# Two conditioned residual layers: gated convolution, windowed attention, and multi-scale pooling

A Trainium2 kernel in Tile, and a series of changes to it. Each change is traced through the code, then its result is given.

The kernel normalises nine 128-token tiles, modulates and transposes them into `h0`, and runs a list of weight items (`p_ab`, `p_v`, `p_qk`, `p_gb`, `p_ga`, attention, output projections, then the second layer). Each weight unit is loaded into a `raw` tile and split into a high and a low float32r part in `whi` and `wlo`; a product with these is three matmuls for each `k`, accumulated in one PSUM bank. `ensure` loads and splits items ahead of use, while convolution work in `streams` and modulation strips in `adq` are issued between the chains. Most long-lived data lie in 24 arena slots, S0 to S23, with one buffer each, so a new tile of a tag waits until every reader of the old one is done. Data dependencies and slot releases order the engines; inside `tc.manual_schedule(engines={E.PE, E.Activation, E.DVE})` those three also keep the written order.

## The inputs

The reference program's inputs, by name, type and shape:

~~~text
x_prompt: float32 [1, 128, 1024]
x_sample: float32 [1, 1024, 1024]
cache_k_0: float32 [1, 128, 8, 64]
cache_v_0: float32 [1, 128, 8, 64]
c: float32 [1, 1024]
c_ctx: float32 [1024]
norm_g_0: float32 [1024]
w_ada_0: float32 [1024, 3072]
b_ada_0: float32 [3072]
w_in_0: float32 [1024, 3584]
conv_w_0: float32 [31, 512]
conv_b_0: float32 [512]
conv_ln_g_0: float32 [512]
conv_ln_b_0: float32 [512]
q_norm_0: float32 [64]
k_norm_0: float32 [64]
rpb_0: float32 [8, 15, 31]
w_out_0: float32 [1024, 1024]
norm_g_1: float32 [1024]
w_ada_1: float32 [1024, 3072]
b_ada_1: float32 [3072]
w_in_1: float32 [1024, 2048]
pool_w_1: float32 [4, 256, 256]
pool_scale_1: float32 [1024]
w_out_1: float32 [1024, 1024]
~~~

## The kernel

This version passes the check below. Parts that the changes do not touch are left out, as marked.

~~~python
from collections import deque
from contextlib import ExitStack
import numpy as np
import concourse.bass as bass
import concourse.tile as tile
from concourse import mybir
from concourse.masks import make_identity
F32 = mybir.dt.float32
F32R = mybir.dt.float32r
AF = mybir.ActivationFunctionType
ALU = mybir.AluOpType
AX = mybir.AxisListType
P = 128
EPS = 1e-6
NEG = -1e30
D = 1024
G = 384
SLOT = 1536
WUNIT = 1024
V_C, V_CC, V_NG, V_BA, V_CB, V_LG, V_LB, V_PS, V_QN, V_KN = 0, 8, (16, 48), (24, 56), 80, 84, 88, 92, 100, 101
CB = (0, 8, 24, 32)
JT = (0, 1, 1, 2)
RS = ((0, 0, 0, 0, 0, 1, 2, 3), (4, 5, 6, 7, 8, 8, 8, 8))
DR0 = ((7, 6, 5, 4, 3, 3, 3, 3), (3, 3, 3, 3, 3, 2, 1, 0))
def body(tc, A, O):
    nc = tc.nc
    with ExitStack() as ctx:
        const = ctx.enter_context(tc.tile_pool(name="const", bufs=1))
        wp = ctx.enter_context(tc.tile_pool(name="wp", bufs=2))
        arena = ctx.enter_context(tc.tile_pool(name="arena", bufs=1))
        tmpp = ctx.enter_context(tc.tile_pool(name="tmpp", bufs=5))
        smp = ctx.enter_context(tc.tile_pool(name="smp", bufs=8))
        psp = ctx.enter_context(tc.tile_pool(name="psp", bufs=1, space=bass.MemoryType.PSUM))
        _body(tc, nc, A, O, const, wp, arena, tmpp, smp, psp)
def _body(tc, nc, A, O, const, wp, arena, tmpp, smp, psp):
    ve, se, gp, te, sy = nc.vector, nc.scalar, nc.gpsimd, nc.tensor, nc.sync
    uid = [0]
    def nm(s):
        uid[0] += 1
        return f"{s}_{uid[0]}"
    def slot(i, dtype=F32, name="s"):
        return arena.tile([P, SLOT], dtype, tag=f"S{i}", bufs=1, name=nm(name))
    def bank(tag):
        return psp.tile([P, 512], F32, tag=tag, bufs={"mm": 4, "tp": 2, "cv": 2}[tag], name=nm(tag))
    def tmp(name="t"):
        return tmpp.tile([P, 512], F32, tag="t", name=nm(name))
    def small(n=16, name="sm"):
        t = smp.tile([P, 16], F32, tag="sm", name=nm(name))
        return t[:, :n]
    def gr_tile(dtype=F32):
        return const.tile([P, 2048], dtype, tag="gr", name=nm("gr"))
    gr = gr_tile()
    def gtile(i):
        return gr[:, i * 512 : (i + 1) * 512]
    def f(ap):
        return ap.bitcast(F32)
    ident = const.tile([P, P], F32, name="ident")
    make_identity(nc, ident)
    mhalf = const.tile([P, 16], F32, name="mhalf")
    gp.memset(mhalf, -0.5)
    corr = {}
    for w in (2, 4, 8, 16):
        t = const.tile([P, w], F32, name=f"corr{w}")
        for i in range(w // 2):
            gp.memset(t[:, i : i + 1], float(w) / (w // 2 + i))
        for i in range(w // 2 - 1):
            gp.memset(t[:, w // 2 + i : w // 2 + i + 1], float(w) / (w - 1 - i))
        corr[w] = t
    rows = tmp("rows")
    for r0, src, n in (
        (V_C, A["c"][0], 8), (V_CC, A["c_ctx"], 8), (V_NG[0], A["norm_g_0"], 8), (V_BA[0], A["b_ada_0"], 24),
    ):
        (se if r0 == V_CC else sy).dma_start(rows[r0 : r0 + n, :P], src.rearrange("(r p) -> r p", p=P))
    XS = (12, 13, 14, 15, 17, 19, 23, 16, 12)
    def x_src(t):
        return A["x_prompt"][0] if t == 8 else A["x_sample"][0, t * P : (t + 1) * P, :]
    xt = {}
    def load_x(t):
        xt[t] = slot(XS[t], name="x")[:, :D]
        last["x"] = sy.dma_start(xt[t], x_src(t)).ins
    def rstd_of(ss, n, scale, width=1):
        r = small(width, "rstd")
        gp.tensor_scalar(r, ss, scale, EPS, ALU.mult, ALU.add)
        gp.tensor_tensor(r, r, mhalf[:, :width], ALU.pow)
        return r
    normal = set()
    def norm_x(t):
        if t in normal:
            return
        normal.add(t)
        if t not in xt:
            load_x(t)
        ss = small(1, "ss")
        se.activation(gr[:, :D], xt[t], AF.Square, accum_out=ss)
        r = rstd_of(ss, D, 1.0 / D)
        ve.tensor_scalar(xt[t], xt[t], r, None, ALU.mult)
    last = {}
    for t in range(3):
        load_x(t)
    NV, NV0 = 102, 48
    V = const.tile([P, NV], F32, name="V")
    vps = bank("tp")
    te.transpose(out=vps[:, :NV0], in_=rows[:NV0, :P], identity=ident[:NV0, :NV0])
    ve.tensor_copy(V[:, :NV0], vps[:, :NV0])
    th0 = small(16, "thc")
    se.activation(th0, V[:, :16], AF.Tanh, scale=0.5)
    cu = small(16, "cu")
    ve.scalar_tensor_tensor(cu, th0, 1.0, V[:, :16], ALU.add, ALU.mult)
    sc = const.tile([P, 8, 2], F32, name="sc")
    ve.tensor_scalar(sc.rearrange("p k c -> p c k"), cu.rearrange("p (c k) -> p c k", c=2), 0.5, None, ALU.mult)
    vq = const.tile([P, 12], F32, name="vq")
    qn8, lgh, lbh = vq[:, 0:1], vq[:, 1:5], vq[:, 5:9]
    kn = V[:, V_KN : V_KN + 1]
    convw = const.tile([P, 4, 32], F32, name="convw")
    rows2, cwn = tmp("rows2"), tmp("cwn")
    knb = const.tile([P, 64], F32, name="knb")
    late = [
# ... lines 118 to 141 left out
    def split(raw, n=WUNIT, c=256):
        hi = wp.tile([P, WUNIT], F32R, tag="whi", bufs=4, name=nm("whi"))
        lo = wp.tile([P, WUNIT], F32R, tag="wlo", bufs=4, name=nm("wlo"))
        se.copy(hi[:, :n], raw[:, :n])
        ve.tensor_tensor(lo[:, :n], raw[:, :n], f(hi[:, :n]), ALU.subtract)
        return hi.rearrange("p (k c) -> p k c", c=c), lo.rearrange("p (k c) -> p k c", c=c)
    def load_raw0(c, u):
        wi = A["w_in_0"]
        mem = slot((18, 20)[c], name="raw")[:, :WUNIT] if u else None
        return load_raw([wi[:, c * P : (c + 1) * P], wi[:, 512 + c * P : 512 + (c + 1) * P]], (4 * u,), mem)[0]
    def load_raw(srcs, at=None, mem=None):
        raws = []
        if srcs and srcs[0].shape[1] == 512:
            for k0 in range(0, srcs[0].shape[0] // P, 2):
                raw = wp.tile([P, WUNIT], F32, tag="raw", bufs=2, name=nm("raw"))
                sy.dma_start(raw.rearrange("p (k c) -> p k c", c=512), srcs[0][k0 * P : (k0 + 2) * P, :].rearrange("(k p) c -> p k c", p=P))
                raws.append((raw, WUNIT, 512))
            return raws
        nk = srcs[0].shape[0] // P if srcs else 0
        for k0 in at or range(0, nk, 4):
            n = min(4, nk - k0)
            raw = mem if mem is not None else wp.tile([P, WUNIT], F32, tag="raw", bufs=2, name=nm("raw"))
            c0 = 0
            for s in srcs:
                w = s.shape[1]
                sy.dma_start(
                    raw.rearrange("p (k c) -> p k c", c=256)[:, :n, c0 : c0 + w],
                    s[k0 * P : (k0 + n) * P, :].rearrange("(k p) c -> p k c", p=P),
                )
                c0 += w
            raws.append((raw, n * 256))
        return raws
    def wsl(units, part, k, c0, n):
        return units[k // 4][part][:, k % 4, c0 : c0 + n]
    def hsl(hs, part, k, g, a=0, n=G):
        return hs[g][k // 4][part][:, k % 4, a : a + n]
    def chain_ws(out, units, c0, hs, g, nk=8, ks=None):
        for k in ks or range(nk):
            for i, (a, b) in enumerate(((0, 0), (0, 1), (1, 0))):
                te.matmul(out, wsl(units, a, k, c0, P), hsl(hs, b, k, g), start=(k == 0 and i == 0), stop=(k == nk - 1 and i == 2))
    def chain_tok(out, units, hs, t):
        g, a = t // 3, (t % 3) * P
        for k in range(8):
            for i, (p, q) in enumerate(((0, 0), (0, 1), (1, 0))):
                te.matmul(out, hsl(hs, p, k, g, a, P), wsl(units, q, k, 0, 256), start=(k == 0 and i == 0), stop=(k == 7 and i == 2))
    streams, owed = [], [0.0]
    def bg(ns):
        owed[0] += ns
        i = 0
        while owed[0] > 0 and i < len(streams):
            v = next(streams[i], 0)
            if v == 0:
                del streams[i]
            elif v is None:
                i += 1
            else:
                owed[0] -= v
        owed[0] = min(owed[0], 0.0)
    def bg_until(cond):
        while streams and not cond():
            if next(streams[0], 0) == 0:
                del streams[0]
    def dma_later(dst, src):
        with tc.issue_after(last["x"]):
            last["d"] = sy.dma_start(dst, src)
    SH = [const.tile([P, 8, 2], F32, name=f"SH{l}") for l in range(2)]
    SC = [const.tile([P, 8, 2], F32, name=f"SC{l}") for l in range(2)]
    gsc = [tc.dram_tile([2, D], F32, name=f"gsc{l}") for l in range(2)]
    def fin_shift(l, dst, src, k0, n):
        b = V[:, V_BA[l] + k0 : V_BA[l] + k0 + n].unsqueeze(2).broadcast_to([P, n, 2])
        ve.tensor_tensor(dst[:, k0 : k0 + n, :], src, b, ALU.add)
    def fin_scale(l, dst, src, k0, n):
        b = V[:, V_BA[l] + 8 + k0 : V_BA[l] + 8 + k0 + n].unsqueeze(2).broadcast_to([P, n, 2])
        g = V[:, V_NG[l] + k0 : V_NG[l] + k0 + n].unsqueeze(2).broadcast_to([P, n, 2])
        ve.tensor_tensor(dst[:, k0 : k0 + n, :], src, b, ALU.add)
        ve.scalar_tensor_tensor(dst[:, k0 : k0 + n, :], dst[:, k0 : k0 + n, :], 1.0, g, ALU.add, ALU.mult)
    WAS = (0, 1, 4, 5, 2, 3, 6, 7, 8, 9, 10, 11, 16, 21, 22, 23)
    ads = [const.tile([P, P], F32, name=f"ads{i}") for i in range(2)]
    for t in ads:
        gp.memset(t, 0.0)
    for t in range(3):
        norm_x(t)
    first_w, wt = {}, {}
    def load_wada(m):
        for kh in range(2):
            for x in range(2):
                t = slot(WAS[4 * m + 2 * kh + x], name="wada")[:, :D].rearrange("p (k c) -> p k c", c=256)
                c0 = x * D + m * 256
                sy.dma_start(t, A["w_ada_0"][kh * 512 : (kh + 1) * 512, c0 : c0 + 256].rearrange("(k p) c -> p k c", p=P))
                wt[m, kh, x] = t
                if m and late:
                    sy.dma_start(*late.pop(0))
    raw0 = {}
    def split_w0(c, u):
        first_w[c, u] = split(*raw0[c, u])
    load_wada(0)
    raw0[0, 0] = load_raw0(0, 0)
    raw0[1, 0] = load_raw0(1, 0)
    for t in range(3, 6):
        load_x(t)
    load_wada(1)
    load_wada(2)
    raw0[0, 1] = load_raw0(0, 1)
    raw0[1, 1] = load_raw0(1, 1)
    load_wada(3)
    for t in (6, 7):
        load_x(t)
    split_w0(0, 0)
    adb = {}
    def ada0_rows(m):
        b = adb[m] = bank("tp")
        for k in range(8):
            for x in range(2):
                for q in range(2):
                    r = 32 * (2 * x + q)
                    te.matmul(
                        b[r : r + 2, :P], sc[:, k, :], wt[m, k // 4, x][:, k % 4, q * P : (q + 1) * P],
                        start=(k == 0), stop=(k == 7), tile_position=(0, r),
                    )
        t = ads[m % 2]
        for r in range(0, P, 32):
            ve.tensor_copy(t[r : r + 2, :], b[r : r + 2, :P])
    def ada0_cols(m):
        adt = adb[m][:, P : 2 * P]
        te.transpose(out=adt[:, :98], in_=ads[m % 2][:98, :], identity=ident[:98, :98])
        av = adt.rearrange("p (x q c) -> p x q c", x=2, q=2)
        fin_shift(0, SH[0], av[:, 0, :, 0:2], 2 * m, 2)
        fin_scale(0, SC[0], av[:, 1, :, 0:2], 2 * m, 2)
    ADS = (14, 15, 17, 13, 16, 12)
    adq = deque()
    def ada_strips(l, col, n, fin):
        st = {}
        def step(k):
            w = slot(ADS[st_i[0] % len(ADS)], name="wad")[:, : 4 * n]
            st_i[0] += 1
            dma_later(w, A[f"w_ada_{l}"][k * P : (k + 1) * P, col : col + 4 * n])
            if k == 0:
                st["b"] = bank("tp")
            for q in range(4):
                r = 32 * q
                te.matmul(
                    st["b"][r : r + 2, :n], sc[:, k, :], w[:, q * n : (q + 1) * n],
                    start=(k == 0), stop=(k == 7), tile_position=(0, r),
                )
            if k == 7:
                st["then"] = fin(st["b"])
        then, owed_turn[:] = list(owed_turn), [lambda: st["then"] and st["then"]()]
        adq.append(then + [lambda k=k: step(k) for k in range(4)])
        adq.append([lambda k=k: step(k) for k in range(4, 8)])
    st_i, owed_turn = [0], []
    def ada_steps(n=1):
        for _ in range(min(n, len(adq))):
            for step in adq.popleft():
                step()
    def ada_cols(l, b, c0):
        t = slot(ADS[st_i[0] % len(ADS)], name="adr")[:, :G]
        st_i[0] += 1
        gp.memset(t[:98, :], 0.0)
        for r in range(0, P, 32):
            ve.tensor_copy(t[r : r + 2, :], b[r : r + 2, :G])
        return lambda: ada_turn(l, t, c0)
    def ada_turn(l, t, c0):
        o = bank("tp")
        for i in range(3):
            te.transpose(out=o[:, i * P : i * P + 98], in_=t[:98, i * P : (i + 1) * P], identity=ident[:98, :98])
        for q in range(4):
            i = 0
            while i < 3 and c0 + 3 * q + i < 16:
                c = c0 + 3 * q + i
                m = min(3 - i, 8 - c % 8)
                src = o[:, :G].rearrange("p (i x) -> p i x", i=3)[:, i : i + m, 32 * q : 32 * q + 2]
                if c < 8:
                    fin_shift(l, SH[l], src, c, m)
                else:
                    fin_scale(l, SC[l], src, c - 8, m)
                i += m
    def ada_gate(l, b, n, q0, a0):
        r, hb = tmp("gr"), tmp("gb")
        g0 = 0
        for q in range(q0, 4):
            a = a0 if q == q0 else 0
            p = slice(32 * q, 32 * q + 2)
            src = A[f"b_ada_{l}"][2 * D + g0 : 2 * D + g0 + n - a]
            sy.dma_start(hb[p, a:n], src.unsqueeze(0).broadcast_to([2, n - a]))
            ve.tensor_tensor(r[p, a:n], b[p, a:n], hb[p, a:n], ALU.add)
            ve.tensor_scalar(r[p, a:n], r[p, a:n], 0.5, None, ALU.mult)
            sy.dma_start(gsc[l][:, g0 : g0 + n - a], r[p, a:n])
            g0 += n - a
    def ada_rest():
        def fin11(b):
            then = ada_cols(1, b, 12)
            ada_gate(1, b, G, 1, P)
            return then
        ada_strips(0, 2 * D, 256, lambda b: ada_gate(0, b, 256, 0, 0))
        ada_strips(1, 0, G, lambda b: ada_cols(1, b, 0))
        ada_strips(1, 4 * G, G, fin11)
        adq.append(list(owed_turn))
    def load_gates(l):
        gt = {}
        for c in range(2):
            for hf in range(2):
                gt[c, hf] = gtile(2 * c + hf)
                sy.dma_start(gt[c, hf], gsc[l][c : c + 1, hf * 512 : (hf + 1) * 512].broadcast_to([P, 512]))
        return gt
    def make_h(g, src, l, hs):
        for k in range(8):
            h_chunk(g, src, l, hs, k, "tp" if k % 2 == 0 else "cv")
    def h_chunk(g, src, l, hs, k, tag):
        b = bank(tag)
        for i in range(3):
            te.transpose(out=b[:, i * P : (i + 1) * P], in_=src[i][:, k * P : (k + 1) * P], identity=ident)
        hi, lo = hsl(hs, 0, k, g), hsl(hs, 1, k, g)
        t = tmp("h")
        for a, e, c in ((0, G, 0),) if g < 2 else ((0, 256, 0), (256, G, 1)):
            s, o = SC[l][:, k, c : c + 1], SH[l][:, k, c : c + 1]
            se.activation(t[:, a:e], b[:, a:e], AF.Identity, bias=o, scale=s)
        ve.tensor_copy(hi, t[:, :G])
        (ve if k % 2 else gp).tensor_tensor(lo, t[:, :G], f(hi), ALU.subtract)
    def hslots(ids):
        return [
            tuple(slot(i, F32R, "h").rearrange("p (k t) -> p k t", t=G) for i in ids[2 * kh : 2 * kh + 2]) for kh in range(2)
        ]
    h0 = {}
    def make_h0(g):
        h0[g] = hslots(range(4 * g, 4 * g + 4))
        for t in range(3 * g, 3 * g + 3):
            norm_x(t)
        make_h(g, [xt[t] for t in range(3 * g, 3 * g + 3)], 0, h0)
    def first_chains():
        bs = {(0, 0): (bank("mm"), bank("mm")), (1, 0): (bank("mm"), bank("mm")), (0, 1): (bank("cv"), bank("cv"))}
        def C(k, which=((0, 0), (1, 0), (0, 1))):
            for x, g in which:
                w = [first_w[x, 0], first_w.get((x, 1))]
                for i in range(2):
                    chain_ws(bs[x, g][i][:, :G], w, i * P, h0, g, ks=(k,))
        def T(k, g):
            h_chunk(g, [xt[t] for t in range(3 * g, 3 * g + 3)], 0, h0, k, "tp")
        h0[0] = hslots(range(4))
        ada0_rows(0)
        ada0_cols(0)
        T(0, 0)
        T(1, 0)
        for k in range(2):
            C(k, ((0, 0),))
        split_w0(1, 0)
        for t in range(3, 6):
            norm_x(t)
        h0[1] = hslots(range(4, 8))
        for k in range(2):
            C(k, ((1, 0),))
        T(0, 1)
        T(1, 1)
        ada0_rows(1)
        for k in range(2):
# ... lines 396 to 400 left out
        for m in (2, 3):
# ... lines 402 to 406 left out
            if m == 2:
                split_w0(0, 1)
            C(2 * m - 1, ((0, 0), (1, 0)))
            T(2 * m + 1, 0)
# ... lines 411 to 420 left out
    VP = const.tile([P, 512], F32, name="VP")
    US = (21, 22, 23)
    UW = 1198
    PIECES = {0: ((0, G, 0),), 1: ((G, G, 0),), 2: ((2 * G, 256, 0), (1024 + 15, P, 256))}
    zc, za, qkn = {}, {}, {}
    ut = {}
    def silu2(ps, out, n=G):
        th = tmp("th")
        se.activation(th[:, :n], ps, AF.Tanh, scale=0.5)
        ve.scalar_tensor_tensor(out, th[:, :n], 1.0, ps, ALU.add, ALU.mult)
    NPTS = (6, 14, 15, 15)
# ... lines 432 to 459 left out
    def conv_stream():
        seq = [(c, g) for c in range(4) for g in range(3)]
        ahead = 0
        for i, (c, g) in enumerate(seq):
            while ready.get(c, 0) < min(3, g + 2):
                yield None
            for k in range(ahead, NPTS[c]):
                pool_tap(c, g, k)
            ahead = 0
            for k in range(NPTS[c], 31):
                tap(c, g, k)
                if i + 1 < len(seq) and ahead < NPTS[seq[i + 1][0]] and ready.get(seq[i + 1][0], 0) >= min(3, seq[i + 1][1] + 2):
                    pool_tap(*seq[i + 1], ahead)
                    ahead += 1
                yield 480.0 if g < 2 else 530.0
            if g == 2:
                done.append(c)
# ... lines 477 to 526 left out
    def p_ab(c):
        def glu(c, g, pa_, pb_):
            if g == 0:
                ut[c] = slot(US[c], name="u")[:, :UW] if c < 3 else gr[:, :UW]
                gp.memset(ut[c][:, 0:15], 0.0)
                gp.memset(ut[c][:, 1039:1054], 0.0)
                gp.memset(ut[c][:, 1182:1197], 0.0)
            th = tmp("th")
            se.activation(th[:, :G], pb_[:, :G], AF.Tanh, scale=0.5)
            for a, n, d in ((0, G, 15 + g * G),) if g < 2 else ((0, 256, 15 + 768), (256, P, 1054)):
                ve.scalar_tensor_tensor(ut[c][:, d : d + n], th[:, a : a + n], 1.0, pa_[:, a : a + n], ALU.add, ALU.mult)
            ready[c] = g + 1
        def chains(x, g, W):
            pa_, pb_ = bank("mm"), bank("mm")
            chain_ws(pa_[:, :G], W, 0, h0, g)
            chain_ws(pb_[:, :G], W, P, h0, g)
            glu(x, g, pa_, pb_)
        def fn(W):
            if c == 0:
                E = mybir.EngineType
                with tc.manual_schedule(engines={E.PE, E.Activation, E.DVE}):
                    bs = first_chains()
                units.update({x: [first_w[x, 0], first_w[x, 1]] for x in range(2)})
                W = units[0]
                late_vectors()
                for x, g in bs:
                    glu(x, g, *bs[x, g])
                make_h0(2)
                chains(1, 1, units[1])
            for g in range(2 if c < 2 else 0, 3):
                chains(c, g, W)
                bg(6000)
                if (c, g) in ((1, 2), (2, 1), (3, 0), (3, 2)):
                    ada_steps()
        return fn
    def p_v(vb):
        def fn(W):
            for t in range(0, 9, 2):
                b = bank("mm")
                n = min(2, 9 - t)
                for i in range(n):
                    chain_tok(b[:, i * 256 : (i + 1) * 256], W, h0, t + i)
                if t == 8:
                    se.copy(VP[:, vb * 256 : (vb + 1) * 256], b[:, :256])
                else:
                    s = tmp("vst")
                    se.copy(s, b)
                    se.dma_start(
                        vs[t * P : (t + 2) * P, vb * 256 : (vb + 1) * 256].rearrange("(a p) c -> p a c", p=P),
                        s.rearrange("p (a c) -> p a c", a=2),
                    )
                bg(4500)
                if (vb, t) in ((0, 4), (1, 0), (1, 6)):
                    ada_steps()
            if vb == 1:
                se.dma_start(O[3][0], VP.rearrange("p (h d) -> p h d", d=64))
        return fn
    def qk_at(t, pr):
        return qkn[t // 3, pr // 2][:, t % 3, (pr % 2) * 256 : (pr % 2) * 256 + 256]
    def p_qk(pr):
        def fn(W):
            if pr == 2:
                bg_until(lambda: len(done) >= 1)
            for t in range(0, 9, 2):
                n = min(2, 9 - t)
                b = bank("mm")
                for i in range(n):
                    chain_tok(b[:, i * 256 : (i + 1) * 256], W, h0, t + i)
                sq = tmp("sq")
                se.activation(sq[:, : n * 256], b[:, : n * 256], AF.Square)
                ss = small(4 * n, "ssq")
                ve.tensor_reduce(ss, sq[:, : n * 256].rearrange("p (h d) -> p h d", d=64), AX.X, ALU.add)
                r = rstd_of(ss, 64, 1.0 / 64, 4 * n)
                for i in range(n):
                    tt = t + i
                    if (tt // 3, pr // 2) not in qkn:
                        qkn[tt // 3, pr // 2] = slot(12 + (tt // 3) * 2 + pr // 2, name="qk").rearrange("p (t c) -> p t c", c=512)
                    ve.tensor_tensor(
                        qk_at(tt, pr).rearrange("p (h d) -> p h d", d=64),
                        b[:, i * 256 : (i + 1) * 256].rearrange("p (h d) -> p h d", d=64),
                        r[:, 4 * i : 4 * i + 4].unsqueeze(2).broadcast_to([P, 4, 64]),
                        ALU.mult,
                    )
                if t == 8:
                    s = tmp("kst")
                    gp.tensor_tensor(
                        s[:, :P].rearrange("p (h d) -> p h d", d=64),
                        qk_at(8, pr)[:, P:].rearrange("p (h d) -> p h d", d=64),
                        knb.unsqueeze(1).broadcast_to([P, 2, 64]),
                        ALU.mult,
                    )
                    gp.dma_start(O[2][0, :, 2 * pr : 2 * pr + 2, :], s[:, :P].rearrange("p (h d) -> p h d", d=64))
                bg(3200)
        return fn
    def p_gb(blk):
        def fn(W):
            if blk == 0:
                bg_until(lambda: len(done) >= 3)
                streams.append(ln_stream())
            for s in range(2):
                for g in range(3):
                    if g not in za:
                        za[g] = slot(21 + g, name="za").rearrange("p (k t) -> p k t", t=G)
                    b = bank("mm")
                    chain_ws(b[:, :G], W, s * P, h0, g)
                    silu2(b[:, :G], za[g][:, 2 * blk + s, :])
                    bg(1500)
        return fn
    def p_ga(W0, W1):
        for g in range(3):
            for i in range(4):
                b = bank("mm")
                chain_ws(b[:, :G], (W0, W1)[i // 2], (i % 2) * P, h0, g)
                bg(1500)
                bg_until(lambda: len(normed) > g)
                t2 = tmp("t2")
                silu2(b[:, :G], t2[:, :G])
                z = zc[g][:, i, :]
# ... lines 645 to 648 left out
    TB = tc.dram_tile([16, 3, 8, 15, 32], F32, name="tbias")
    def bias_table():
        t = slot(16, name="neg")
        gp.memset(t[:, :1440], NEG)
        dma_later(TB.rearrange("a b c d e -> (a b) (c d e)"), t[:, :1440])
        rp = A["rpb_0"]
        cs = 3 * 8 * 15 * 32
        def fill(jt, cq, n, w0, dw, i0, di):
            dst = bass.AP(TB.tensor, TB.offset + cq * cs + jt * 3840 + w0, [[32, 120], [cs + dw, n], [1, 16]])
            src = bass.AP(rp.tensor, rp.offset + i0, [[31, 120], [di, n], [1, 16]])
            sy.dma_start(dst, src)
        fill(0, 0, 8, 0, 0, 15, -1)
        fill(0, 8, 8, 0, 1, 7, 0)
        fill(1, 0, 16, 0, 1, 7, 0)
        fill(2, 0, 8, 8, 1, 7, 0)
        fill(2, 8, 8, 16, 0, 7, -1)
    EX = tc.dram_tile([8, 16, 3, 8, 256], F32, name="texp")
    def bias_windows():
        for m in range(8):
            sy.dma_start(
                EX[m].rearrange("q j h k -> (q j h) k"),
                TB[:, :, :, 7 - m : 15 - m, :].rearrange("q j h r w -> (q j h) (r w)"),
            )
    hold = {}
    BS = ((0, 1), (6, 7))
    QS = ((2, 3), (10, 11))
    KS = ((4, 5), (9, 12))
    VS = ((None, 8), (14, 16))
# ... lines 677 to 696 left out
    def ctx_v():
        flat = A["cache_v_0"][0].rearrange("m h d -> m (h d)")
        s = flat.rearrange("(r w) c -> r w c", r=4)
        for j in range(4):
            rot = CB[j] % 32
            if rot == 0:
                dma_later(vwd[j, 4], flat)
            else:
                d = vwd[j, 4].rearrange("(r w) c -> r w c", r=4)
                dma_later(d[:, : 32 - rot, :], s[:, rot:, :])
                dma_later(d[:, 32 - rot :, :], s[:, :rot, :])
# ... lines 708 to 723 left out
    H = (slice(0, 64), slice(64, 128))
    def prep(pr):
        st = {}
        def two_parts(b, hi, lo, sc_):
            se.activation(hi, b, AF.Copy, scale=sc_)
            return lambda: ve.scalar_tensor_tensor(lo, b, sc_, f(hi), ALU.mult, ALU.subtract)
# ... lines 730 to 775 left out
    def scores(step):
# ... lines 777 to 780 left out
        def matmuls(i):
# ... lines 782 to 788 left out
            ps.append(wp.tile([P, 2, 512], F32, tag="whi", bufs=4, name=nm("p")))
# ... lines 790 to 795 left out
        def exp(i, e):
            p, st = ps[i][:, e, :], sts[i]
            se.activation(p, p, AF.Exp, bias=st[:, e : e + 1], scale=-1.0, accum_out=st[:, 2 + e : 3 + e])
# ... lines 799 to 804 left out
    def turn(tb, p):
        for x in range(4):
            te.transpose(out=tb[:, x * P : (x + 1) * P], in_=p[:, x * P : (x + 1) * P], identity=ident)
    def values(step, pts, vw):
        pr, hf, j0 = step
        ob = bank("cv")
        order = (4, 0, 1, 2) if hf == 0 else (1, 2, 3, 4)
        for i in range(2):
            for n, x in enumerate(order):
                for e in range(2):
                    te.matmul(
                        ob[64 * e : 64 * e + 64, i * P : (i + 1) * P], vw[j0 + i][x][:, 64 * e : 64 * e + 64],
                        pts[i][:, e, n * P : (n + 1) * P], start=(n == 0), stop=(n == 3),
                    )
        def gate():
            r = 0
            for zp, m in za_tok(pr, hf * 512, 512):
                nr = m // 64
                zv = zp.rearrange("p (r c) -> p r c", c=64)[:, :, 16 * j0 : 16 * j0 + 32].rearrange("p r (j c) -> p r j c", j=2)
                ov = ob[:, : 2 * P].rearrange("p (j r c) -> p r j c", j=2, c=16)[:, r : r + nr, :, :]
                ve.tensor_tensor(zv, ov, zv, ALU.mult)
                r += nr
        return gate
# ... lines 828 to 860 left out
    STEPS = [(pr, hf, j0) for pr in range(4) for hf in range(2) for j0 in (0, 2)]
# ... lines 862 to 872 left out
    def first_scores():
        mm, ex, norm, ps = hold["S"] = scores(STEPS[0])
        for i in range(2):
            mm(i)
            for e in range(2):
                ex(i, e)
            norm(i)
    def new_pt():
        return [wp.tile([P, 2, 512], F32, tag="wlo", bufs=4, name=nm("pt")) for _ in range(2)]
    def attention():
        E = mybir.EngineType
        with tc.manual_schedule(engines={E.PE, E.Activation, E.DVE}):
            attention_steps()
    def attention_steps():
        nonlocal gr
        n = len(STEPS)
        sc_, vw, pts = {0: hold["S"]}, {0: hold["V"]}, {}
        right = load_right(0, (13, 15, 17, 2, 3, 4))
        for s in range(n + 1):
            i, pr = s % 4, s // 4
            nxt = None
            if s + 1 < n:
                nxt = sc_[s + 1] = scores(STEPS[s + 1])
                nxt[0](0)
                nxt[0](1)
                if pr < 3 and i in (0, 2):
                    bias_load(pr + 1, i // 2)
            if i == 0 and pr < 4:
                pieces = prep(pr + 1) if pr < 3 else []
                prompt = prompt_attention(pr)
                if pr < 3:
                    work = (pieces[0], pieces[2], pieces[4], None), (None, None, None, prompt[1]), (pieces[1], pieces[3], prompt[0], prompt[2])
                else:
                    work = (None,) * 4, (None, prompt[1], None, None), (prompt[0], prompt[2], None, None)
            if s == n - 2:
                zs_part(0, 0)
            if s == n - 1:
                zs_part(0, 1)
                zs_part(1, 0)
                zs_part(1, 1)
            if s == n:
                out0_ahead(1)
                units[L0_AT] = [split(*r) for r in raws[L0_AT]]
            if nxt:
                nxt[1](0, 0)
            a = work[0][i]("cv") if s < n and work[0][i] else None
            gate = values(STEPS[s - 1], pts.pop(s - 1), vw[STEPS[s - 1][0]]) if s else None
            if nxt:
                nxt[1](0, 1)
                nxt[1](1, 0)
            if a:
                a()
            if nxt:
                nxt[2](0)
            if gate:
                gate()
            if s < n and work[1][i]:
                work[1][i]("cv")()
            if s == n - 1:
                out0_ahead(0)
            if s == n:
                break
            ps = sc_.pop(s)[3]
            pt = pts[s] = new_pt()
            tbs = [bank("tp"), bank("tp"), bank("cv")]
            for x in range(3):
                turn(tbs[x], ps[x // 2][:, x % 2, :])
            for x in range(2):
                se.copy(pt[0][:, x, :], tbs[x])
            if nxt:
                nxt[1](1, 1)
            b = work[2][i]("tp") if work[2][i] else None
            tb = bank("tp")
            turn(tb, ps[1][:, 1, :])
            se.copy(pt[1][:, 0, :], tbs[2])
            ve.tensor_copy(pt[1][:, 1, :], tb)
            if nxt:
                nxt[2](1)
            if b:
                b()
            if i == 2 and pr < 3:
                vw[pr + 1] = v_load(pr + 1)
            if n - 6 <= s < n - 1:
                hold["R"] = next(right)
            if s == n - 3:
                gr = gr_tile()
                hold["gate"] = load_gates(0)
                y_of(0)
                y_of(1)
            if s == n - 2:
                raws[L0_AT] = load_raw(items[L0_AT][0])
    def load_right(l, ids, ahead=2):
        hi = [slot(i, F32R, "wrh").rearrange("p (k c) -> p k c", c=512) for i in ids[:3]]
        lo = [slot(i, F32R, "wrl").rearrange("p (k c) -> p k c", c=512) for i in ids[3:]]
        rvs = []
        def load(k0):
            raw = wp.tile([P, WUNIT], F32, tag="raw", bufs=2, name=nm("raw"))
            rvs.append(raw.rearrange("p (k c) -> p k c", c=512))
            sy.dma_start(rvs[-1], A[f"w_out_{l}"][k0 * P : (k0 + 2) * P, 512:1024].rearrange("(k p) c -> p k c", p=P))
        for k0 in range(0, 2 * ahead, 2):
            load(k0)
        yield hi, lo
        for k0 in range(0, 8, 2):
            rv = rvs[k0 // 2]
            for k in (k0, k0 + 1):
                if k % 2 and l:
                    se.copy(hi[k // 3][:, k % 3, :], rv[:, k - k0, :])
                else:
                    gp.tensor_scalar(hi[k // 3][:, k % 3, :], rv[:, k - k0, :], 1.0, 0.0, ALU.mult, ALU.add)
                ve.tensor_tensor(lo[k // 3][:, k % 3, :], rv[:, k - k0, :], f(hi[k // 3][:, k % 3, :]), ALU.subtract)
            if k0 + 2 * ahead < 8:
                load(k0 + 2 * ahead)
            yield hi, lo
# ... lines 986 to 991 left out
    def zpart(zs, src, kh):
        hi, lo = (z[:, 4 * kh : 4 * kh + 4, :] for z in zs)
        se.copy(hi, src)
        ve.tensor_tensor(lo, src, f(hi), ALU.subtract)
    def out_left(zs, WL, c0=0, n=512):
        b = bank("mm")
        for k in range(8):
# ... lines 999 to 1015 left out
    def y_of(t):
        y0[t] = slot((0, 1, 6, 16)[t % 4], name="y")[:, :D]
        sy.dma_start(y0[t], x_src(t))
    def zs_part(t, kh):
        g, a = t // 3, (t % 3) * P
        if t not in zs0:
            zs0[t] = [slot(i, F32R, "zs")[:, :D].rearrange("p (k t) -> p k t", t=P) for i in ((5, 8), (7, 9))[t % 2]]
        zpart(zs0[t], (zc, za)[kh][g][:, :, a : a + P], kh)
    def out0_ahead(t):
        first_out[t] = out_right(zs0[t], hold["R"])
# ... lines 1026 to 1072 left out
    UPS = (0, 1)
    DS = ((2, 3), (6, 7))
    z1, dd = {}, {}
    PU0, PU1, PUW = 8, 8 + 1024 + 8, 8 + 1024 + 8 + 128 + 8
    SEG = ((0, PU0, G, 0, 1, 0), (1, PU0 + G, G, 0, 0, 0), (2, PU0 + 2 * G, 256, 0, 0, 1), (2, PU1, P, 256, 1, 1))
    def p_u(gi_):
        def fn(W):
            w = 2 << gi_
            for s in range(2):
                u = slot(UPS[s], name="up")[:, :PUW]
                gp.memset(u[:, 0:PU0], 0.0)
                gp.memset(u[:, PU0 + 1024 : PU1], 0.0)
                gp.memset(u[:, PU1 + P : PUW], 0.0)
                for g in range(3):
                    b = bank("mm")
                    chain_ws(b[:, :G], W, s * P, h1, g)
                    if g < 2:
                        se.copy(u[:, PU0 + g * G : PU0 + (g + 1) * G], b[:, :G])
                    else:
                        se.copy(u[:, PU0 + 768 : PU0 + 1024], b[:, :256])
                        se.copy(u[:, PU1 : PU1 + P], b[:, 256:G])
                    bg(2500)
                hi, lo = (slot(i, F32R, "d")[:, : 3 * G] for i in DS[s])
                dd[s] = (hi, lo)
                streams.append(pool_stream(u, hi, lo, w))
# ... lines 1098 to 1129 left out
        def fn(W):
            for s in range(2):
                k = 2 * gi_ + s
                for g in range(3):
                    if (g, k // 4) not in z1:
                        z1[g, k // 4] = slot(Z1S[g][k // 4], name="z1").rearrange("p (k t) -> p k t", t=G)
                    b = bank("mm")
                    chain_ws(b[:, :G], W, s * P, h1, g)
                    silu2(b[:, :G], z1[g, k // 4][:, k % 4, :])
                    bg(3500)
        return fn
    def p_pool(gi_):
        def fn(W):
            bg_until(lambda: False)
            for s in range(2):
                k = 2 * gi_ + s
                for g in range(3):
                    b = bank("mm")
                    n = 0
                    for kk in range(2):
                        for p, q in ((0, 0), (0, 1), (1, 0)):
                            te.matmul(
                                b[:, :G], wsl(W, p, kk, s * P, P), dd[kk][q][:, g * G : (g + 1) * G], start=(n == 0), stop=(n == 5)
                            )
                            n += 1
                    zv = z1[g, k // 4][:, k % 4, :]
                    ve.scalar_tensor_tensor(zv, b[:, :G], V[:, V_PS + k : V_PS + k + 1], zv, ALU.mult, ALU.mult)
        return fn
    wi0, wi1 = A["w_in_0"], A["w_in_1"]
    items = []
    for c in range(4):
        items.append(([wi0[:, c * P : (c + 1) * P], wi0[:, 512 + c * P : 512 + (c + 1) * P]], p_ab(c)))
    for vb in range(2):
        items.append(([wi0[:, 2560 + vb * 256 : 2560 + (vb + 1) * 256]], p_v(vb)))
    for pr in range(4):
        items.append(([wi0[:, 1536 + pr * P : 1536 + (pr + 1) * P], wi0[:, 2048 + pr * P : 2048 + (pr + 1) * P]], p_qk(pr)))
    for blk in range(2):
        items.append(([wi0[:, 3072 + blk * 256 : 3072 + (blk + 1) * 256]], p_gb(blk)))
    def keep(key, then=None):
        def fn(W):
            hold[key] = W
            if then:
                then()
        return fn
    items.append(([wi0[:, 1024:1280]], keep("GA")))
    items.append(([wi0[:, 1280:1536]], lambda W: p_ga(hold["GA"], W)))
    L0_AT = len(items) + 1
    items.append(([], lambda W: attention()))
    items.append(([A["w_out_0"][0:512, 0:512]], keep("L0")))
    def go_out0():
        out0(hold["L0"] + hold["L1"], hold["R"], hold["gate"])
    items.append(([A["w_out_0"][512:1024, 0:512]], keep("L1", go_out0)))
    for gi_ in range(4):
        items.append(([wi1[:, gi_ * 256 : (gi_ + 1) * 256]], p_u(gi_)))
        items.append(([wi1[:, 1024 + gi_ * 256 : 1024 + (gi_ + 1) * 256]], p_g(gi_)))
        items.append(([A["pool_w_1"][gi_]], p_pool(gi_)))
    items.append(([A["w_out_1"][0:512, 0:512]], keep("L0")))
    def go_out1():
        *_, WR = load_right(1, (10, 11, 12, 14, 18, 21))
        gate = load_gates(1)
        out1(hold["L0"] + hold["L1"], WR, gate, z1)
    items.append(([A["w_out_1"][512:1024, 0:512]], keep("L1", go_out1)))
    ada_rest()
    streams.append(conv_stream())
    raws = {0: (), 1: ()}
    units = {0: None, 1: None}
    def ensure(i_split, i_raw):
        for j in range(len(items)):
            if j <= i_raw and j not in raws:
                raws[j] = load_raw(items[j][0])
            if j <= i_split and j not in units:
                units[j] = [split(*r) for r in raws[j]]
    ahead = {0: (1, 1), L0_AT - 3: (1, 1), L0_AT - 2: (0, 0), L0_AT - 1: (0, 0), L0_AT: (1, 1), L0_AT + 1: (0, 1), len(items) - 3: (1, 1), len(items) - 2: (1, 1)}
    for i in range(len(items)):
        a, b = ahead.get(i, (1, 2))
        ensure(i + a, i + b)
        if i == 1:
            bias_table()
        if i == 7:
            bias_windows()
        if i == 8:
            ctx_v()
            v_windows()
        items[i][1](units[i])
_INS = ['x_prompt', 'x_sample', 'cache_k_0', 'cache_v_0', 'c', 'c_ctx', 'norm_g_0', 'w_ada_0', 'b_ada_0',
        'w_in_0', 'conv_w_0', 'conv_b_0', 'conv_ln_g_0', 'conv_ln_b_0', 'q_norm_0', 'k_norm_0', 'rpb_0',
        'w_out_0', 'norm_g_1', 'w_ada_1', 'b_ada_1', 'w_in_1', 'pool_w_1', 'pool_scale_1', 'w_out_1']
_OUTS = [(1, 128, 1024), (1, 1024, 1024), (1, 128, 8, 64), (1, 128, 8, 64)]
def kernel(**inputs):
# ... lines 1219 to 1223 left out
    for name in _INS:
        a = _np.ascontiguousarray(inputs[name])
        arrays[f"in_{name}"] = a
        a_in[name] = nc.dram_tensor(f"in_{name}", a.shape, mybir.dt.from_np(a.dtype), kind="ExternalInput").ap()
    for i, shape in enumerate(_OUTS):
        a_out.append(nc.dram_tensor(f"out_{i}", shape, mybir.dt.float32, kind="ExternalOutput").ap())
    with tile.TileContext(nc, schedule_with_timeline_sim=True) as tc:
        body(tc, a_in, a_out)
    r = _run(nc, [arrays], core_ids=[0])
    return tuple(r.results[0][f"out_{i}"] for i in range(len(_OUTS)))
~~~

## The check

Each version is built for the chip and then run in the instruction-level simulator with its race detector on. The run must end, and the outputs must be finite and agree with the reference within bounds. A version can fail by a data race (a PSUM bank conflict among them), a semaphore race, a deadlock, NaN or inf, wrong values, a read of memory that it has not written, or a refusal by the build. The simulator fills memory that was never written with NaN and refuses most reads of bytes that still belong to an earlier tile. Tile gives a tile its slot at its first write; tiles of one tag take their slots in the order in which the code first writes them, while other ready work may be reordered; a deadlock over slots is found when the kernel is built.

## Change 1, to the kernel above

~~~diff
--- before.py
+++ after.py
@@ -71,7 +71,7 @@
         (V_C, A["c"][0], 8), (V_CC, A["c_ctx"], 8), (V_NG[0], A["norm_g_0"], 8), (V_BA[0], A["b_ada_0"], 24),
     ):
         (se if r0 == V_CC else sy).dma_start(rows[r0 : r0 + n, :P], src.rearrange("(r p) -> r p", p=P))
-    XS = (12, 13, 14, 15, 17, 19, 23, 16, 12)
+    XS = (12, 13, 14, 15, 17, 19, 20, 12, 13)
     def x_src(t):
         return A["x_prompt"][0] if t == 8 else A["x_sample"][0, t * P : (t + 1) * P, :]
     xt = {}
@@ -91,7 +91,7 @@
         if t not in xt:
             load_x(t)
         ss = small(1, "ss")
-        se.activation(gr[:, :D], xt[t], AF.Square, accum_out=ss)
+        se.activation(slot(18, name="junk")[:, :D], xt[t], AF.Square, accum_out=ss)
         r = rstd_of(ss, D, 1.0 / D)
         ve.tensor_scalar(xt[t], xt[t], r, None, ALU.mult)
     last = {}
@@ -236,16 +236,14 @@
         first_w[c, u] = split(*raw0[c, u])
     load_wada(0)
     raw0[0, 0] = load_raw0(0, 0)
-    raw0[1, 0] = load_raw0(1, 0)
     for t in range(3, 6):
         load_x(t)
+    raw0[1, 0] = load_raw0(1, 0)
     load_wada(1)
     load_wada(2)
     raw0[0, 1] = load_raw0(0, 1)
     raw0[1, 1] = load_raw0(1, 1)
     load_wada(3)
-    for t in (6, 7):
-        load_x(t)
     split_w0(0, 0)
     adb = {}
     def ada0_rows(m):
@@ -267,7 +265,7 @@
         av = adt.rearrange("p (x q c) -> p x q c", x=2, q=2)
         fin_shift(0, SH[0], av[:, 0, :, 0:2], 2 * m, 2)
         fin_scale(0, SC[0], av[:, 1, :, 0:2], 2 * m, 2)
-    ADS = (14, 15, 17, 13, 16, 12)
+    ADS = (14, 15, 17, 16, 12, 13)
     adq = deque()
     def ada_strips(l, col, n, fin):
         st = {}
@@ -284,23 +282,19 @@
                     start=(k == 0), stop=(k == 7), tile_position=(0, r),
                 )
             if k == 7:
-                st["then"] = fin(st["b"])
-        then, owed_turn[:] = list(owed_turn), [lambda: st["then"] and st["then"]()]
-        adq.append(then + [lambda k=k: step(k) for k in range(4)])
-        adq.append([lambda k=k: step(k) for k in range(4, 8)])
-    st_i, owed_turn = [0], []
-    def ada_steps(n=1):
-        for _ in range(min(n, len(adq))):
-            for step in adq.popleft():
-                step()
+                fin(st["b"])
+        for k in range(8):
+            adq.append(lambda k=k: step(k))
+    st_i = [0]
+    def ada_steps(n=None):
+        while adq and n != 0:
+            adq.popleft()()
+            n = None if n is None else n - 1
     def ada_cols(l, b, c0):
-        t = slot(ADS[st_i[0] % len(ADS)], name="adr")[:, :G]
-        st_i[0] += 1
-        gp.memset(t[:98, :], 0.0)
+        t = tmp("adr")
+        gp.memset(t[:98, :G], 0.0)
         for r in range(0, P, 32):
-            ve.tensor_copy(t[r : r + 2, :], b[r : r + 2, :G])
-        return lambda: ada_turn(l, t, c0)
-    def ada_turn(l, t, c0):
+            ve.tensor_copy(t[r : r + 2, :G], b[r : r + 2, :G])
         o = bank("tp")
         for i in range(3):
             te.transpose(out=o[:, i * P : i * P + 98], in_=t[:98, i * P : (i + 1) * P], identity=ident[:98, :98])
@@ -329,13 +323,11 @@
             g0 += n - a
     def ada_rest():
         def fin11(b):
-            then = ada_cols(1, b, 12)
+            ada_cols(1, b, 12)
             ada_gate(1, b, G, 1, P)
-            return then
         ada_strips(0, 2 * D, 256, lambda b: ada_gate(0, b, 256, 0, 0))
         ada_strips(1, 0, G, lambda b: ada_cols(1, b, 0))
         ada_strips(1, 4 * G, G, fin11)
-        adq.append(list(owed_turn))
     def load_gates(l):
         gt = {}
         for c in range(2):
@@ -383,9 +375,9 @@
         T(1, 0)
         for k in range(2):
             C(k, ((0, 0),))
-        split_w0(1, 0)
         for t in range(3, 6):
             norm_x(t)
+        split_w0(1, 0)
         h0[1] = hslots(range(4, 8))
         for k in range(2):
             C(k, ((1, 0),))
@@ -556,8 +548,7 @@
             for g in range(2 if c < 2 else 0, 3):
                 chains(c, g, W)
                 bg(6000)
-                if (c, g) in ((1, 2), (2, 1), (3, 0), (3, 2)):
-                    ada_steps()
+                ada_steps(2 if c else 1)
         return fn
     def p_v(vb):
         def fn(W):
@@ -576,8 +567,7 @@
                         s.rearrange("p (a c) -> p a c", a=2),
                     )
                 bg(4500)
-                if (vb, t) in ((0, 4), (1, 0), (1, 6)):
-                    ada_steps()
+                ada_steps(1)
             if vb == 1:
                 se.dma_start(O[3][0], VP.rearrange("p (h d) -> p h d", d=64))
         return fn
@@ -585,6 +575,8 @@
         return qkn[t // 3, pr // 2][:, t % 3, (pr % 2) * 256 : (pr % 2) * 256 + 256]
     def p_qk(pr):
         def fn(W):
+            if pr == 0:
+                ada_steps()
             if pr == 2:
                 bg_until(lambda: len(done) >= 1)
             for t in range(0, 9, 2):
@@ -890,6 +882,7 @@
         right = load_right(0, (13, 15, 17, 2, 3, 4))
         for s in range(n + 1):
             i, pr = s % 4, s // 4
+            last_ = pr == 3
             nxt = None
             if s + 1 < n:
                 nxt = sc_[s + 1] = scores(STEPS[s + 1])
@@ -900,10 +893,7 @@
             if i == 0 and pr < 4:
                 pieces = prep(pr + 1) if pr < 3 else []
                 prompt = prompt_attention(pr)
-                if pr < 3:
-                    work = (pieces[0], pieces[2], pieces[4], None), (None, None, None, prompt[1]), (pieces[1], pieces[3], prompt[0], prompt[2])
-                else:
-                    work = (None,) * 4, (None, prompt[1], None, None), (prompt[0], prompt[2], None, None)
+                ab = ([*prompt, None], [None] * 4) if last_ else ((pieces[0], pieces[2], pieces[4], prompt[1]), (pieces[1], pieces[3], prompt[0], prompt[2]))
             if s == n - 2:
                 zs_part(0, 0)
             if s == n - 1:
@@ -915,7 +905,7 @@
                 units[L0_AT] = [split(*r) for r in raws[L0_AT]]
             if nxt:
                 nxt[1](0, 0)
-            a = work[0][i]("cv") if s < n and work[0][i] else None
+            a = ab[0][i]("cv") if s < n and ab[0][i] else None
             gate = values(STEPS[s - 1], pts.pop(s - 1), vw[STEPS[s - 1][0]]) if s else None
             if nxt:
                 nxt[1](0, 1)
@@ -926,8 +916,6 @@
                 nxt[2](0)
             if gate:
                 gate()
-            if s < n and work[1][i]:
-                work[1][i]("cv")()
             if s == n - 1:
                 out0_ahead(0)
             if s == n:
@@ -941,7 +929,7 @@
                 se.copy(pt[0][:, x, :], tbs[x])
             if nxt:
                 nxt[1](1, 1)
-            b = work[2][i]("tp") if work[2][i] else None
+            b = ab[1][i]("tp") if ab[1][i] else None
             tb = bank("tp")
             turn(tb, ps[1][:, 1, :])
             se.copy(pt[1][:, 0, :], tbs[2])
~~~

The change moves several x tiles and the `norm_x` scratch to other slots, queues ada work as single steps, and reorders the `prompt` pieces in attention. Two things are to be checked: whether every step in `adq` runs before `qkn` takes its slots, and whether the `junk` tiles in S18 and the splits of `raw0[0, 1]` can proceed in the order written.

Three `ada_strips` calls put 3 × 8 = 24 steps in `adq`, and `fin` runs inside the step with k == 7. `p_ab` takes 1 step for c = 0, 2 for c = 1, and 3 × 2 for each of c = 2 and 3, which is 15. `p_v` takes one per t, five per `vb`, so the 24th step is issued in `p_v(1)` at t = 6. `if pr == 0:` drains again before `qkn` first takes S12, S14 and S16. Every step is written ahead of those tiles.

S18 has one buffer. After the `junk` tiles of t = 0 to 2, `load_raw0(0, 1)` writes its raw tile there; the next first write is the `junk` of `norm_x(3)` in `first_chains`. The raw tile is freed by `split_w0(0, 1)` under `if m == 2:`, which is written later.

`tc.manual_schedule` holds Activation to the written order there. The Square needs S18, S18 needs the `se.copy` of that split, and the `se.copy` is queued behind the Square. The circle is closed and the build cannot place either.

Verdict: it deadlocks.

Result: the version deadlocked.

~~~text
DeadlockException: Deadlock detected!
Tile neg_168_1030 (needed by I-1031, InstMemset from kernel.py::644) is waiting for a slot of tag 'S16' of pool 'arena' (bufs=1); all of that tag's slots are held by wada_39_220.
Tile u_112_738 (needed by I-739, InstMemset from kernel.py::523) is waiting for a slot of tag 'S21' of pool 'arena' (bufs=1); all of that tag's slots are held by wada_40_223.
Tile u_114_745 (needed by I-746, InstMemset from kernel.py::523) is waiting for a slot of tag 'S22' of pool 'arena' (bufs=1); all of that tag's slots are held by wada_41_226.
Tile u_182_1178 (needed by I-1179, InstMemset from kernel.py::523) is waiting for a slot of tag 'S23' of pool 'arena' (bufs=1); all of that tag's slots are held by wada_42_228.
[cut]
~~~

## Change 2, to the kernel above

~~~diff
--- before.py
+++ after.py
@@ -71,7 +71,7 @@
         (V_C, A["c"][0], 8), (V_CC, A["c_ctx"], 8), (V_NG[0], A["norm_g_0"], 8), (V_BA[0], A["b_ada_0"], 24),
     ):
         (se if r0 == V_CC else sy).dma_start(rows[r0 : r0 + n, :P], src.rearrange("(r p) -> r p", p=P))
-    XS = (12, 13, 14, 15, 17, 19, 23, 16, 12)
+    XS = (12, 13, 14, 15, 17, 19, 20, 12, 13)
     def x_src(t):
         return A["x_prompt"][0] if t == 8 else A["x_sample"][0, t * P : (t + 1) * P, :]
     xt = {}
@@ -91,7 +91,7 @@
         if t not in xt:
             load_x(t)
         ss = small(1, "ss")
-        se.activation(gr[:, :D], xt[t], AF.Square, accum_out=ss)
+        se.activation(slot(18, name="junk")[:, :D], xt[t], AF.Square, accum_out=ss)
         r = rstd_of(ss, D, 1.0 / D)
         ve.tensor_scalar(xt[t], xt[t], r, None, ALU.mult)
     last = {}
~~~

The change assigns x tiles 6, 7 and 8 to S20, S12 and S13, and gives the Square output of `norm_x` a `junk` tile in S18. Two things are to be checked: whether S18 can pass between `raw0[0, 1]` and the `junk` tiles in the order of first writes, and whether S20 can pass from `raw0[1, 1]` to `xt[6]` without a circular wait.

The tag S18 has `bufs=1`, and its first writes come in this order: `junk` for t = 0, 1 and 2, then the DMA of `raw0[0, 1]`, then `junk` for t = 3, 4 and 5. The raw tile is read by the `se.copy` and the subtraction of `split_w0(0, 1)`. That call stands under `if m == 2:` in `first_chains`, below `for t in range(3, 6):` with its `norm_x(t)`.

Activation is in the engine set of `tc.manual_schedule`, so the Square of t = 3 comes before that `se.copy`. The Square lacks S18, the raw tile keeps S18 until the `se.copy` has read it, and the `se.copy` cannot pass the Square. The circle has no free step.

S20 goes from `raw0[1, 1]` to `xt[6]`. `units.update` reads `first_w[1, 1]` directly after `first_chains()`, and only `split_w0` binds it, so that split is written inside. `xt[6]` is first read by `make_h0(2)` afterwards, and its DMA is on `sy`, outside the manual set. This wait runs one way; the S18 circle is what deadlocks.

Verdict: it deadlocks.

Result: the version deadlocked.

~~~text
DeadlockException: Deadlock detected!
Tile neg_166_1023 (needed by I-1024, InstMemset from kernel.py::652) is waiting for a slot of tag 'S16' of pool 'arena' (bufs=1); all of that tag's slots are held by wada_39_220.
Tile u_114_742 (needed by I-743, InstMemset from kernel.py::531) is waiting for a slot of tag 'S21' of pool 'arena' (bufs=1); all of that tag's slots are held by wada_40_223.
Tile u_116_749 (needed by I-750, InstMemset from kernel.py::531) is waiting for a slot of tag 'S22' of pool 'arena' (bufs=1); all of that tag's slots are held by wada_41_226.
Tile u_183_1184 (needed by I-1185, InstMemset from kernel.py::531) is waiting for a slot of tag 'S23' of pool 'arena' (bufs=1); all of that tag's slots are held by wada_42_228.
[cut]
~~~

## Change 3, to the kernel above

This one passes the check and is taken as given; some later changes start from it.

~~~diff
--- before.py
+++ after.py
@@ -618,6 +618,67 @@
                     gp.dma_start(O[2][0, :, 2 * pr : 2 * pr + 2, :], s[:, :P].rearrange("p (h d) -> p h d", d=64))
                 bg(3200)
         return fn
+    wide, wide_raw = [], []
+    def wide_load(k0):
+        raw = wp.tile([P, WUNIT], F32, tag="raw", bufs=2, name=nm("raw"))
+        for x in range(2):
+            c0 = 1536 + 512 * x + 256
+            sy.dma_start(
+                raw.rearrange("p (k c) -> p k c", c=512)[:, :, x * 256 : (x + 1) * 256],
+                A["w_in_0"][k0 * P : (k0 + 2) * P, c0 : c0 + 256].rearrange("(k p) c -> p k c", p=P),
+            )
+        wide_raw.append(raw)
+    def wide_split(n):
+        for _ in range(n):
+            wide.append(split(wide_raw[len(wide)], c=512))
+            if len(wide_raw) < 4:
+                wide_load(2 * len(wide_raw))
+    def p_qk_wide(W):
+        def chain(b, t, ks):
+            g, a = t // 3, (t % 3) * P
+            for k in ks:
+                for i, (p, q) in enumerate(((0, 0), (0, 1), (1, 0))):
+                    te.matmul(b, hsl(h0, p, k, g, a, P), wide[k // 2][q][:, k % 2, :], start=(k == 0 and i == 0), stop=(k == 7 and i == 2))
+        def finish(b, t):
+            sq = tmp("sq")
+            se.activation(sq, b, AF.Square)
+            ss = small(8, "ssq")
+            ve.tensor_reduce(ss, sq.rearrange("p (h d) -> p h d", d=64), AX.X, ALU.add)
+            r = rstd_of(ss, 64, 1.0 / 64, 8)
+            if (t // 3, 1) not in qkn:
+                qkn[t // 3, 1] = slot(12 + (t // 3) * 2 + 1, name="qk").rearrange("p (t c) -> p t c", c=512)
+            o = qkn[t // 3, 1][:, t % 3, :].rearrange("p (y x h d) -> p x y h d", y=2, x=2, d=64)
+            for x in range(2):
+                ve.tensor_tensor(
+                    o[:, x], b[:, x * 256 : (x + 1) * 256].rearrange("p (y h d) -> p y h d", y=2, d=64),
+                    r[:, 4 * x : 4 * x + 4].rearrange("p (y h) -> p y h", y=2).unsqueeze(3).broadcast_to([P, 2, 2, 64]), ALU.mult,
+                )
+            bg(3200)
+        bg_until(lambda: len(done) >= 1)
+        lo_, hi_ = range(4), range(4, 8)
+        for ts in ((0, 1), (2,), (3,), (4,), (5,), (6,), (7, 8)):
+            bs = [bank("mm") for _ in ts]
+            if len(ts) == 1:
+                chain(bs[0], ts[0], range(8))
+            else:
+                for ks in (lo_, hi_):
+                    for b, t in zip(bs, ts):
+                        chain(b, t, ks)
+                    if ks is lo_ and ts[1] == 8:
+                        units[9] = [split(*r) for r in raws[9]]
+            for b, t in zip(bs, ts):
+                finish(b, t)
+            if ts[0] == 3:
+                raws[9] = load_raw(items[9][0])
+        s = tmp("kst")
+        for pr in (2, 3):
+            gp.tensor_tensor(
+                s[:, (pr - 2) * P : (pr - 1) * P].rearrange("p (h d) -> p h d", d=64),
+                qk_at(8, pr)[:, P:].rearrange("p (h d) -> p h d", d=64),
+                knb.unsqueeze(1).broadcast_to([P, 2, 64]),
+                ALU.mult,
+            )
+        gp.dma_start(O[2][0, :, 4:8, :], s[:, : 2 * P].rearrange("p (h d) -> p h d", d=64))
     def p_gb(blk):
         def fn(W):
             if blk == 0:
~~~

## Change 4, on top of change 3

~~~diff
--- before.py
+++ after.py
@@ -585,13 +585,15 @@
         return qkn[t // 3, pr // 2][:, t % 3, (pr % 2) * 256 : (pr % 2) * 256 + 256]
     def p_qk(pr):
         def fn(W):
-            if pr == 2:
-                bg_until(lambda: len(done) >= 1)
             for t in range(0, 9, 2):
                 n = min(2, 9 - t)
                 b = bank("mm")
                 for i in range(n):
                     chain_tok(b[:, i * 256 : (i + 1) * 256], W, h0, t + i)
+                if pr == 1 and t == 4:
+                    wide_split(2)
+                if pr == 1 and t == 8:
+                    wide_split(2)
                 sq = tmp("sq")
                 se.activation(sq[:, : n * 256], b[:, : n * 256], AF.Square)
                 ss = small(4 * n, "ssq")
@@ -1222,8 +1224,9 @@
         items.append(([wi0[:, c * P : (c + 1) * P], wi0[:, 512 + c * P : 512 + (c + 1) * P]], p_ab(c)))
     for vb in range(2):
         items.append(([wi0[:, 2560 + vb * 256 : 2560 + (vb + 1) * 256]], p_v(vb)))
-    for pr in range(4):
+    for pr in range(2):
         items.append(([wi0[:, 1536 + pr * P : 1536 + (pr + 1) * P], wi0[:, 2048 + pr * P : 2048 + (pr + 1) * P]], p_qk(pr)))
+    items.append(([], p_qk_wide))
     for blk in range(2):
         items.append(([wi0[:, 3072 + blk * 256 : 3072 + (blk + 1) * 256]], p_gb(blk)))
     def keep(key, then=None):
@@ -1252,8 +1255,8 @@
     items.append(([A["w_out_1"][512:1024, 0:512]], keep("L1", go_out1)))
     ada_rest()
     streams.append(conv_stream())
-    raws = {0: (), 1: ()}
-    units = {0: None, 1: None}
+    raws = {0: (), 1: (), 8: ()}
+    units = {0: None, 1: None, 8: None}
     def ensure(i_split, i_raw):
         for j in range(len(items)):
             if j <= i_raw and j not in raws:
@@ -1267,6 +1270,8 @@
         if i == 1:
             bias_table()
         if i == 7:
+            for k0 in (0, 2):
+                wide_load(k0)
             bias_windows()
         if i == 8:
             ctx_v()
~~~

The change replaces the last two `p_qk` items with `p_qk_wide`, with `wide_load` called at `i == 7` and `wide_split` inside `p_qk(1)`. Two things are to be checked: whether `finish` writes `qkn` in the layout `qk_at` reads, and whether the `raw`, `whi` and `wlo` buffers can serve `wide` and item 9 in the order that `ensure` and `wide_split` write them.

`wide_load` puts q columns from 1792 in the first 256 columns of a unit row and k columns from 2304 in the next 256. `finish` views `qkn[t // 3, 1]` as `(y x h d)`: y the pair, x the q or k half, h the head. It fills half x from `b[:, x * 256 : (x + 1) * 256]`, read as (y h d). Pair 2 + y lies at column 256y, q before k, which is the slice `qk_at` takes.

The `raw` tag has 2 buffers, and item 9 needs two tiles. At i == 7 the default (1, 2) runs `ensure(8, 9)`, which loads `raws[9]` into both. `wide_load(0)`, written next, must wait for one of them.

`raws[9]` is freed by its split, which `ensure(9, 10)` writes at i == 8, after `p_qk(1)` and its four `wide` splits. In first-write order its `whi` tiles follow theirs. The first `wide` copy needs `wide_raw[0]`, that needs a `raw` buffer, the buffer needs the split of `raws[9]`, and that split comes after the `wide` copies in `whi`. Nothing can go first.

Verdict: it deadlocks.

Result: the version deadlocked.

~~~text
DeadlockException: Deadlock detected!
Tile bias_520_4413 (needed by I-4414, InstMemset from kernel.py::746) is waiting for a slot of tag 'S0' of pool 'arena' (bufs=1); all of that tag's slots are held by h_50_249.
Tile bias_521_4416 (needed by I-4417, InstMemset from kernel.py::746) is waiting for a slot of tag 'S1' of pool 'arena' (bufs=1); all of that tag's slots are held by h_51_250.
Tile bias_544_4591 (needed by I-4592, InstMemset from kernel.py::746) is waiting for a slot of tag 'S6' of pool 'arena' (bufs=1); all of that tag's slots are held by h_69_346.
Tile bias_545_4594 (needed by I-4595, InstMemset from kernel.py::746) is waiting for a slot of tag 'S7' of pool 'arena' (bufs=1); all of that tag's slots are held by h_70_347.
[cut]
~~~

## Change 5, on top of change 3

~~~diff
--- before.py
+++ after.py
@@ -585,13 +585,15 @@
         return qkn[t // 3, pr // 2][:, t % 3, (pr % 2) * 256 : (pr % 2) * 256 + 256]
     def p_qk(pr):
         def fn(W):
-            if pr == 2:
-                bg_until(lambda: len(done) >= 1)
             for t in range(0, 9, 2):
                 n = min(2, 9 - t)
                 b = bank("mm")
                 for i in range(n):
                     chain_tok(b[:, i * 256 : (i + 1) * 256], W, h0, t + i)
+                if pr == 1 and t == 4:
+                    wide_split(2)
+                if pr == 1 and t == 8:
+                    wide_split(2)
                 sq = tmp("sq")
                 se.activation(sq[:, : n * 256], b[:, : n * 256], AF.Square)
                 ss = small(4 * n, "ssq")
@@ -1222,8 +1224,9 @@
         items.append(([wi0[:, c * P : (c + 1) * P], wi0[:, 512 + c * P : 512 + (c + 1) * P]], p_ab(c)))
     for vb in range(2):
         items.append(([wi0[:, 2560 + vb * 256 : 2560 + (vb + 1) * 256]], p_v(vb)))
-    for pr in range(4):
+    for pr in range(2):
         items.append(([wi0[:, 1536 + pr * P : 1536 + (pr + 1) * P], wi0[:, 2048 + pr * P : 2048 + (pr + 1) * P]], p_qk(pr)))
+    items.append(([], p_qk_wide))
     for blk in range(2):
         items.append(([wi0[:, 3072 + blk * 256 : 3072 + (blk + 1) * 256]], p_gb(blk)))
     def keep(key, then=None):
@@ -1252,21 +1255,23 @@
     items.append(([A["w_out_1"][512:1024, 0:512]], keep("L1", go_out1)))
     ada_rest()
     streams.append(conv_stream())
-    raws = {0: (), 1: ()}
-    units = {0: None, 1: None}
+    raws = {0: (), 1: (), 8: ()}
+    units = {0: None, 1: None, 8: None}
     def ensure(i_split, i_raw):
         for j in range(len(items)):
             if j <= i_raw and j not in raws:
                 raws[j] = load_raw(items[j][0])
             if j <= i_split and j not in units:
                 units[j] = [split(*r) for r in raws[j]]
-    ahead = {0: (1, 1), L0_AT - 3: (1, 1), L0_AT - 2: (0, 0), L0_AT - 1: (0, 0), L0_AT: (1, 1), L0_AT + 1: (0, 1), len(items) - 3: (1, 1), len(items) - 2: (1, 1)}
+    ahead = {0: (1, 1), 6: (1, 1), 7: (0, 0), 8: (0, 0), L0_AT - 3: (1, 1), L0_AT - 2: (0, 0), L0_AT - 1: (0, 0), L0_AT: (1, 1), L0_AT + 1: (0, 1), len(items) - 3: (1, 1), len(items) - 2: (1, 1)}
     for i in range(len(items)):
         a, b = ahead.get(i, (1, 2))
         ensure(i + a, i + b)
         if i == 1:
             bias_table()
         if i == 7:
+            for k0 in (0, 2):
+                wide_load(k0)
             bias_windows()
         if i == 8:
             ctx_v()
~~~

The change replaces the last two `p_qk` items with `p_qk_wide`, fed by `wide_load` and `wide_split`, and adds `ahead` entries for items 6 to 8. Two things are to be checked: whether four `whi` and four `wlo` buffers suffice for `units[7]`, `wide` and `units[9]` in first-write order, and whether `finish` places heads in `qkn` where `qk_at` expects them.

With `6: (1, 1)`, `ensure(7, 7)` splits `raws[7]` into two `whi` and two `wlo` tiles, which frees both `raw` buffers. At i == 7 and 8 the pair `(0, 0)` adds nothing, so `wide_load(0)` and `wide_load(2)` take those buffers. In `p_qk(1)` the split at t == 4 takes the two pairs that `units[6]` left: 2 + 2 = 4. The split at t == 8 follows the last `chain_tok` on `units[7]` and takes its two.

`raws[9]` is loaded at `ts[0] == 3`, into buffers emptied by the second `wide_split`. `units[9]` is split after the `lo_` chains of tiles 7 and 8, the last reads of `wide[0]` and `wide[1]`; `hi_` uses only `wide[2]` and `wide[3]`. Each new `raw`, `whi` or `wlo` tile waits only on reads written earlier. `p_qk_wide` keeps `bg_until(lambda: len(done) >= 1)` ahead of its first write to S13, S15 and S17.

A bank row holds q of pairs 2 and 3, then k of both, 128 columns each. `finish` writes it through `(y x h d)`, so pair 2 + y starts at column 256y with q, then k at 128 further. `qk_at` slices that.

Verdict: it passes the check.

Result: the version passed the check.

## Change 6, to the kernel above

~~~diff
--- before.py
+++ after.py
@@ -329,13 +329,11 @@
             g0 += n - a
     def ada_rest():
         def fin11(b):
-            then = ada_cols(1, b, 12)
+            ada_cols(1, b, 12)
             ada_gate(1, b, G, 1, P)
-            return then
         ada_strips(0, 2 * D, 256, lambda b: ada_gate(0, b, 256, 0, 0))
         ada_strips(1, 0, G, lambda b: ada_cols(1, b, 0))
         ada_strips(1, 4 * G, G, fin11)
-        adq.append(list(owed_turn))
     def load_gates(l):
         gt = {}
         for c in range(2):
~~~

The change makes `fin11` return nothing and no longer appends the final `owed_turn` list to `adq` in `ada_rest`. Two things are to be checked: whether the `ada_steps` calls still run every remaining entry of `adq` before `load_gates` reads `gsc`, and whether every column of `SH[1]` and `SC[1]` that `h_chunk` reads is written by some `ada_turn`.

Each `ada_strips` call appends two entries, so three strips give six. `ada_steps()` is called at four `(c, g)` points in `p_ab` and three `(vb, t)` points in `p_v`, seven calls of one entry each, and the last finds `adq` empty. Both `ada_gate` calls run inside a step with k == 7 and write 4 × 256 and 256 + 384 + 384 columns of `gsc`, 1024 each, ahead of attention and of `load_gates`. The gates are complete.

The transposes run one strip late: `st["then"]` of strip n is called at the head of strip n + 1. The strip with c0 = 0 is turned by the third strip's first entry and covers c = 0 to 11, which is `SH[1]` columns 0 to 7 and `SC[1]` columns 0 to 3. `SC[1]` columns 4 to 7 are c = 12 to 15, from `ada_cols(1, b, 12)`.

That call copies the rows and returns a lambda that does the turn, which `fin11` now drops, and no entry remains to run it. `fin_scale` never writes those four columns. `h_chunk` passes `SC[l][:, k, c : c + 1]` as `scale` for k = 4 to 7, so layer 1 reads unwritten memory.

Verdict: it reads memory that it has not written, or goes out of bounds.

Result: the version read memory that it had not written, or went out of bounds.

~~~text
RuntimeError: Attempt to read data for sbuf tensor SC1_140 (id: 29) accessed memory that's uninitialized
~~~
